# A change to a kernel

A Trainium2 kernel in Tile. Each change is traced through the code before it is run; then its result is given, and at the end why.

## The inputs

From the reference program:

~~~python
D_MODEL = 1024
BATCH = 1
SEQ = 512
DEPTH = 1
HEAD_DIM = 64
HEADS_PER_GROUP = 4
ATTN_PAIRS = ((128, 1), (512, 4), (2048, 16))
N_GROUPS = 3
N_ATTN_HEADS = N_GROUPS * HEADS_PER_GROUP
ATTN_WIDTH = N_ATTN_HEADS * HEAD_DIM
ATTN_OUT_WIDTH = HEADS_PER_GROUP * HEAD_DIM
ATTN_BLOCK = 128
ALIBI_MAX_EXP = 8.0
CONF_WIDTH = 768
CONF_KERNEL = 31
SC_WIDTH = 768
SC_KERNEL = 3
N_BRANCHES = 3
D_FF = 2816
FFN_KERNEL = 3
NORM_EPS = 1e-6
IN_WIDTHS = (ATTN_WIDTH, ATTN_WIDTH, ATTN_WIDTH, CONF_WIDTH, CONF_WIDTH, SC_WIDTH, SC_WIDTH, SC_WIDTH, N_BRANCHES * D_MODEL)
IN_WIDTH = 3 * ATTN_WIDTH + 2 * CONF_WIDTH + 3 * SC_WIDTH + N_BRANCHES * D_MODEL
kernel_name = 'hybrid_dilated_attn_conformer_shortconv_block'
_first_inputs = setup_inputs
_narrow_inputs = setup_inputs
~~~

The reference program's inputs, by name, type and shape:

~~~text
x: float32 [1, 512, 1024]
norm1_g: float32 [1, 1024]
w_in: float32 [1, 1024, 9216]
conf_dw_w: float32 [1, 31, 768]
conf_dw_b: float32 [1, 768]
conf_ln_g: float32 [1, 768]
conf_ln_b: float32 [1, 768]
w_conf_out: float32 [1, 768, 1024]
sc_dw_w: float32 [1, 3, 768]
w_sc_out: float32 [1, 768, 1024]
w_attn_out: float32 [1, 256, 1024]
w_o: float32 [1, 1024, 1024]
norm2_g: float32 [1, 1024]
w_up: float32 [1, 1024, 5632]
ffn_dw_w: float32 [1, 3, 5632]
w_down: float32 [1, 2816, 1024]
final_g: float32 [1024]
~~~

## The kernel

This version passes the check below.

~~~python
from collections import deque
from contextlib import ExitStack
import numpy as np
import concourse.bass as bass
import concourse.tile as tile
from concourse import mybir
from concourse._compat import with_exitstack
F32 = mybir.dt.float32
F32R = mybir.dt.float32r
AF = mybir.ActivationFunctionType
ALU = mybir.AluOpType
AX = mybir.AxisListType
P = 128
D = 1024
S = 512
KD = D // P
HEADS = 4
HD = 64
CONF = 768
KC = CONF // P
CONF_K = 31
DFF = 2816
KF = DFF // P
EPS = 1e-6
NEG = -1e30
N_HEADS_ALL = 12
UNIT = 8
N_UNITS = 1280
QUAD = ("r11", "s1", "s2", "r12", "s3", "s4", "r22")
MID = 1
WARM, WIDE = 16, 256
EVERY = 1
RAW = 3
KEEP = 3
CONV = 1.4
GAP = 2
BUSY, FREE = 2.4, 2.7
QFREE = 1.4
G1, G2 = 0, 8
CW = 16
CB = CW + KC * CONF_K
LG = CB + KC
LB = LG + KC
SW = LB + KC
FW = SW + KC * 3
NPAR = FW + 2 * KF * 3
BRANCHES = (("w_sc_out", 2, KC), ("w_attn_out", 0, 2), ("w_conf_out", 1, KC))
def quad_units(name, pairs):
    return [(name, 2 * i + odd, p[f]) for f, odd in ((0, 0), (0, 1), (1, 0), (1, 1)) for p in pairs for i in range(KD // 2)]
def plan():
    steps = [("n", c) for c in range(54)]
    c = 54
    for name, _, n in BRANCHES:
        for q in range(2):
            steps += [(kind, c) for kind in QUAD]
            c += 4
            if name == "w_sc_out":
                continue
            steps += [("n", c + i) for i in range(n // 2)]
            c += n // 2
    steps += [("n", i) for i in range(c, N_UNITS // UNIT)]
    return steps
def weight_units():
    aw = CONF // P
    a0, g0 = 18, 18 + aw
    b0, c0, x0 = 30, 36, 42
    gate0 = 48
    u = []
    for j in range(KC):
        for k in range(KD):
            u += [("w_in", k, a0 + j), ("w_in", k, g0 + j)]
    for g in range(3):
        for m in (0, 6):
            for p in range(2):
                u += [("w_in", k, m + 2 * g + p) for k in range(KD)]
        if g == 0:
            for k in range(KD):
                u += [("w_in", k, 12 + p) for p in range(2)]
    for k in range(KD):
        u += [("w_in", k, 14 + p) for p in range(4)]
    for j in range(KC):
        for m in (c0, x0, b0):
            u += [("w_in", k, m + j) for k in range(KD)]
    u += [("w_sc_out", k, j) for j in range(KD) for k in range(KC)]
    for name, br, n in BRANCHES:
        for q in range(2):
            c = gate0 + br * KD + 4 * q
            u += quad_units("w_in", [(c, c + 1), (c + 2, c + 3)])
            u += [(name, k, 4 * q + i) for i in range(4) for k in range(n)] if name != "w_sc_out" else []
    for j in range(KD):
        u += [("w_o", k, j) for k in range(KD)]
    for j in range(KF):
        for m in (j, KF + j):
            u += [("w_up", k, m) for k in range(KD)]
    for k in range(KF):
        u += [("w_down", k, c) for c in range(KD)]
    assert len(u) == N_UNITS
    return u
def score_bias():
    slopes = np.exp2(-8.0 * np.arange(1, N_HEADS_ALL + 1, dtype=np.float32) / np.float32(N_HEADS_ALL)).astype(np.float32)
    i = np.arange(P)
    out = np.zeros((4, P, 512), np.float32)
    q, k = i[:, None], np.arange(256)[None, :]
    steps = q + P - k
    ok = (steps >= 0) & (steps <= 128)
    for p in range(2):
        for h in range(2):
            b = np.where(ok, -(slopes[2 * p + h] * steps.astype(np.float32)), np.float32(NEG))
            out[p, :, h * 256 : (h + 1) * 256] = b
    s1 = i[:, None] - i[None, :]
    s2 = s1 // 4
    ok1 = (s1 >= 0) & (s1 <= 128)
    ok2 = (s1 >= 0) & (s2 <= 128) & (s1 % 4 == 0)
    for p in range(2):
        for h in range(2):
            b1 = np.where(ok1, -(slopes[4 + 2 * p + h] * (s1 * 4).astype(np.float32)), np.float32(NEG))
            b2 = np.where(ok2, -(slopes[8 + 2 * p + h] * (s2 * 16).astype(np.float32)), np.float32(NEG))
            out[2 + p, :, h * 256 : h * 256 + 128] = b1
            out[2 + p, :, h * 256 + 128 : (h + 1) * 256] = b2
    return out
def selector():
    s = np.zeros((4, 256), np.float32)
    for h in range(4):
        s[h, (h // 2) * 128 + (h % 2) * 64 : (h // 2) * 128 + (h % 2) * 64 + 64] = 1.0
    return s
@with_exitstack
def trunk(ctx: ExitStack, tc: tile.TileContext, xT, wts, par, bias, sel, ident, fg, out):
    nc = tc.nc
    cp = ctx.enter_context(tc.tile_pool(name="cp", bufs=1))
    wp = ctx.enter_context(tc.tile_pool(name="wp", bufs=3))
    tp = ctx.enter_context(tc.tile_pool(name="tp", bufs=49))
    ap = ctx.enter_context(tc.tile_pool(name="ap", bufs=KC))
    sp = ctx.enter_context(tc.tile_pool(name="sp", bufs=2))
    kp = ctx.enter_context(tc.tile_pool(name="kp", bufs=8))
    psum = ctx.enter_context(ExitStack())
    banks = {}
    def share(**kinds):
        psum.close()
        for n, bufs in kinds.items():
            banks[n] = psum.enter_context(tc.tile_pool(name=f"{n}{bufs}", bufs=bufs, space=bass.MemoryType.PSUM))
    share(ps=8)
    V, A, T = nc.vector, nc.scalar, nc.tensor
    def t512(dt=F32, name="t"):
        return tp.tile([P, S], dt, tag="t", name=name)
    def long_tile(name):
        return ap.tile([P, S + CONF_K - 1], F32, tag="ap", name=name)
    def ps512(name="ps"):
        return banks["ps"].tile([P, 512], F32, tag="ps", name=name)
    steps = plan()
    chunks = {}
    w32s = {}
    quarters = {}
    anchor = [None]
    def w_tile(c, name):
        return wp.tile([P, UNIT * P], F32, tag="w32", name=f"{name}_{c}", bufs=W32)
    def w_load(c, i, load=((0, UNIT * P),)):
        if c not in w32s:
            w32s[c] = w_tile(c, "w32")
        for a, b in load:
            nc.sync.dma_start(w32s[c][:, a:b], wts[i][:, a:b])
        return w32s[c]
    def w_source(c):
        kind, i = steps[c]
        if c in w32s:
            return
        if kind == "n":
            w_load(c, i)
            return
        def quarter(n):
            t = w_tile(c, n)
            nc.sync.dma_start(t, wts[i + ("r11", "r12", "r21", "r22").index(n)])
            quarters[i, n] = t
            return t
        q = lambda n: quarters[i, n]
        sub = lambda o, a, b: V.tensor_tensor(out=o, in0=a, in1=b, op=ALU.subtract)
        if kind in ("r11", "r12"):
            t = quarter(kind)
        elif kind == "s1":
            a, b = quarter("r21"), quarter("r22")
            t = quarters[i, "s"] = w_tile(c, "s")
            nc.gpsimd.tensor_tensor(out=t, in0=a, in1=b, op=ALU.add)
        elif kind == "s2":
            t = q("s")
            sub(t, t, q("r11"))
        elif kind == "s3":
            t = q("r11")
            nc.gpsimd.tensor_tensor(out=t, in0=t, in1=q("r21"), op=ALU.subtract)
        elif kind == "s4":
            t = q("r12")
            sub(t, t, q("s"))
        else:
            t = q("r22")
        w32s[c] = t
    def w_parts(c):
        if c not in chunks:
            chunks[c] = tuple(wp.tile([P, UNIT * P], F32R, tag="w" + n, name=f"w{n}_{c}", bufs=WB) for n in ("hi", "lo"))
        return chunks[c]
    def w_split(c, s):
        hi, lo = (q[:, s] for q in w_parts(c))
        A.copy(hi, w32s[c][:, s])
        anchor[0] = V.tensor_tensor(out=lo, in0=w32s[c][:, s], in1=hi.bitcast(F32), op=ALU.subtract).ins
    WB = 4
    W32 = 6
    AHEAD = 2
    state = {"step": 0, "block": 0, "prepped": 0}
    def ahead(c):
        while state["prepped"] <= min(c + AHEAD, len(steps) - 1):
            p = state["prepped"]
            w_source(p)
            with ExitStack() as order:
                if p == 2:
                    for q in last:
                        order.enter_context(tc.issue_after(q))
                w_split(p, slice(0, UNIT * P))
            if p + 1 < len(steps):
                w_source(p + 1)
            state["prepped"] += 1
    def take(n=1):
        c, o = state["step"], state["block"]
        assert o + n <= UNIT
        ahead(c)
        state["block"] = (o + n) % UNIT
        state["step"] += (o + n) // UNIT
        hi, lo = chunks[c]
        return hi[:, o * P : (o + n) * P], lo[:, o * P : (o + n) * P]
    def mm3(ps, w, x, first, last):
        T.matmul(ps, w[0], x[0], start=first, stop=False)
        T.matmul(ps, w[0], x[1], start=False, stop=False)
        T.matmul(ps, w[1], x[0], start=False, stop=last)
    zero = cp.tile([P, WIDE], F32R, name="zero")
    V.memset(zero.bitcast(F32), 0.0)
    warm = ps512("warm")
    for _ in range(WARM):
        T.matmul(warm[:, :WIDE], zero[:, :P], zero, start=True, stop=True)
    ones32 = cp.tile([P, P], F32, name="ones32")
    V.memset(ones32, 1.0)
    ones = cp.tile([P, P], F32R, name="ones")
    A.copy(ones, ones32)
    par_sb = cp.tile([P, NPAR], F32, name="par_sb")
    def pc(i):
        return par_sb[:, i : i + 1]
    xts = [t512(name=f"xT{k}") for k in range(KD)]
    w_load(0, 0, ((0, 256),))
    nc.sync.dma_start(xts[0], xT[0])
    nc.sync.dma_start(par_sb[:, :CW], par[:, :CW])
    w_load(0, 0, ((256, 1024),))
    for k in range(1, 4):
        nc.sync.dma_start(xts[k], xT[k])
    for h in range(2):
        w_load(1, 1, ((h * 512, h * 512 + 512),))
        for k in range(4 + 2 * h, 6 + 2 * h):
            nc.sync.dma_start(xts[k], xT[k])
    nc.sync.dma_start(par_sb[:, CW:], par[:, CW:])
    state["prepped"] = 2
    ident_sb = cp.tile([P, P], F32, name="ident_sb")
    sel32 = cp.tile([4, 256], F32, name="sel32")
    sel_sb = cp.tile([4, 256], F32R, name="sel_sb")
    last = []
    def split(src, name, hi_scale=None, into=None):
        hi, lo = into or (t512(F32R, name + "h"), t512(F32R, name + "l"))
        if hi_scale is None:
            A.copy(hi, src)
            V.tensor_tensor(out=lo, in0=src, in1=hi.bitcast(F32), op=ALU.subtract)
        else:
            a = A.activation(hi, src, AF.Copy, scale=hi_scale)
            b = V.scalar_tensor_tensor(out=lo, in0=src, scalar=hi_scale, in1=hi.bitcast(F32), op0=ALU.mult, op1=ALU.subtract)
            last[:] = [a.ins, b.ins]
        return hi, lo
    def tt(out, a, b, op):
        V.tensor_tensor(out=out, in0=a, in1=b, op=op)
    def sumup(parts, name):
        acc = t512(name=name + "acc")
        tt(acc, parts[0], parts[1], ALU.add)
        for q in parts[2:]:
            tt(acc, acc, q, ALU.add)
        return split(acc, name + "s")
    def colsum(hi, lo, name):
        ps = ps512(name + "ps")
        T.matmul(ps, ones, hi, start=True, stop=False)
        T.matmul(ps, ones, lo, start=False, stop=True)
        return ps
    def rsqrt_of(ps, n, name):
        a = t512(name=name + "a")
        V.tensor_scalar(out=a, in0=ps, scalar1=1.0 / n, scalar2=EPS, op0=ALU.mult, op1=ALU.add)
        y = t512(name=name + "y")
        A.activation(y, a, AF.Sqrt)
        r = t512(name=name + "r")
        V.reciprocal(out=r, in_=y)
        A.activation(y, r, AF.Square)
        V.scalar_tensor_tensor(out=y, in0=y, scalar=-0.5, in1=a, op0=ALU.mult, op1=ALU.mult)
        V.scalar_tensor_tensor(out=r, in0=y, scalar=1.5, in1=r, op0=ALU.add, op1=ALU.mult)
        return r
    class Queue:
        def __init__(self):
            self.q = deque()
        def add(self, fn, cost=0.7):
            self.q.append((cost, fn))
        credit = 0.0
        def run(self, budget):
            self.credit += budget
            while self.q and self.credit > 0:
                cost, fn = self.q.popleft()
                with tc.issue_after(anchor[0]):
                    fn()
                self.credit -= cost
        def drain(self):
            self.run(1e9)
    due = {}
    now = [0]
    starts = deque()
    def later(n, fn):
        due.setdefault(now[0] + n, []).append(fn)
    def slot():
        slot_(0)
    def slot_(free):
        now[0] += 1
        for fn in due.pop(now[0], ()):
            fn()
        if starts and now[0] % EVERY == 0:
            starts.popleft()()
        conv.run(free or (BUSY if due else FREE))
    xg = []
    for k in range(KD):
        with ExitStack() as order:
            for q in last:
                order.enter_context(tc.issue_after(q))
            w_split(k // 4, slice(k % 4 * 256, (k % 4 + 1) * 256))
            xg.append(split(xts[k], f"xg{k}", pc(G1 + k)))
    box = {}
    def squares():
        sq = []
        for k in range(KD):
            q = t512(name=f"sq{k}")
            A.activation(q, xts[k], AF.Square)
            sq.append(q)
        return sumup(sq, "n1")
    def hn_of(k):
        def fn():
            y = t512(name=f"hy{k}")
            V.scalar_tensor_tensor(out=y, in0=xts[k], scalar=pc(G1 + k), in1=box["r1"], op0=ALU.mult, op1=ALU.mult)
            hn[k] = split(y, f"hn{k}")
        return fn
    hn = [None] * KD
    conv = Queue()
    apad = []
    cacc = [None] * KC
    def conf_in(j, between=None):
        pa, pg = ps512(f"pa{j}"), ps512(f"pg{j}")
        for k in range(KD):
            if between and k == MID:
                between()
            wa, wg = take(), take()
            mm3(pa, wa, xg[k], k == 0, k == KD - 1)
            mm3(pg, wg, xg[k], k == 0, k == KD - 1)
        return pa, pg
    def conf_gate(j, pa, pg):
        r1 = box["r1"]
        g = t512(name=f"cg{j}")
        tt(g, pg, r1, ALU.mult)
        A.activation(g, g, AF.Sigmoid)
        a = long_tile(f"ca{j}")
        V.memset(a[:, : CONF_K - 1], 0.0)
        av = a[:, CONF_K - 1 :]
        tt(av, pa, r1, ALU.mult)
        tt(av, av, g, ALU.mult)
        apad.append(a)
    def conv_tasks(j):
        def first():
            cacc[j] = t512(name=f"cc{j}")
            V.tensor_scalar(out=cacc[j], in0=apad[j][:, 0:512], scalar1=pc(CW + j * CONF_K), scalar2=pc(CB + j), op0=ALU.mult, op1=ALU.add)
        def tap(t):
            return lambda: V.scalar_tensor_tensor(
                out=cacc[j], in0=apad[j][:, t : t + 512], scalar=pc(CW + j * CONF_K + t), in1=cacc[j], op0=ALU.mult, op1=ALU.add
            )
        return [first] + [tap(t) for t in range(1, CONF_K)]
    conf = [None] * KC
    def ln_tasks():
        def mean_sum():
            parts = sumup(cacc, "lm")
            later(2, lambda: mean(parts))
        def mean(parts):
            ps = colsum(*parts, "lm")
            box["mu"] = t512(name="mu")
            A.activation(box["mu"], ps, AF.Copy, scale=1.0 / CONF)
            for i in range(2):
                later(1 + i, lambda i=i: centre(i))
        def centre(i):
            for j in range(3 * i, 3 * i + 3):
                tt(cacc[j], cacc[j], box["mu"], ALU.subtract)
                q = t512(name=f"lq{j}")
                A.activation(q, cacc[j], AF.Square)
                box[f"lq{j}"] = q
            if i == 1:
                later(1, var_sum)
        def var_sum():
            parts = sumup([box[f"lq{j}"] for j in range(KC)], "lv")
            later(2, lambda: var(parts))
        def var(parts):
            box["lr"] = rsqrt_of(colsum(*parts, "lv"), CONF, "lv")
            for i in range(2):
                later(1 + i, lambda i=i: done(i))
        def done(i):
            for j in range(3 * i, 3 * i + 3):
                tt(cacc[j], cacc[j], box["lr"], ALU.mult)
                y = t512(name=f"cy{j}")
                A.activation(y, cacc[j], AF.Silu, scale=pc(LG + j), bias=pc(LB + j))
                conf[j] = split(y, f"cf{j}")
        conv.add(mean_sum, 5)
    def perm(ap):
        return ap.rearrange("p (i c) -> p c i", c=4)
    def qk_tile(name, permuted):
        ps = ps512(name)
        for k in range(KD):
            mm3(ps, take(), hn[k], k == 0, k == KD - 1)
        hi, lo = t512(F32R, name + "h"), t512(F32R, name + "l")
        if permuted:
            v4 = lambda t: t.rearrange("p (c i) -> p c i", c=4)
            A.copy(v4(hi), perm(ps))
            tt(v4(lo), perm(ps), v4(hi.bitcast(F32)), ALU.subtract)
        else:
            A.copy(hi, ps)
            tt(lo, ps, hi.bitcast(F32), ALU.subtract)
        return hi, lo
    def k_blocks(name):
        hi, lo = (kp.tile([P, 1024], F32R, tag="kb", name=name + n) for n in "hl")
        v = lambda q, h: q[h * HD : (h + 1) * HD].rearrange("p (t h i) -> p t h i", t=4, h=2)
        for q in (hi, lo):
            for h in range(2):
                nc.gpsimd.memset(v(q.bitcast(F32), h)[:, :, 1 - h], 0.0)
        ps = ps512(name)
        for k in range(KD):
            mm3(ps, take(), hn[k], k == 0, k == KD - 1)
        for h in range(2):
            src = perm(ps[h * HD : (h + 1) * HD])
            A.copy(v(hi, h)[:, :, h], src)
            tt(v(lo, h)[:, :, h], src, v(hi.bitcast(F32), h)[:, :, h], ALU.subtract)
        return hi, lo
    vt = {}
    U = {}
    stats = {}
    def v_tiles(s, n):
        pss = [ps512(f"pv{s}{t}") for t in range(4)]
        for k in range(KD):
            wh, wl = take(n // P)
            for t in range(4):
                if s == 0:
                    xh, xl = (q[:, t * P : (t + 1) * P] for q in hn[k])
                else:
                    xh, xl = (perm(q)[:, t] for q in hn[k])
                o = pss[t][:, :n]
                T.matmul(o, xh, wh, start=k == 0, stop=False)
                T.matmul(o, xl, wh, start=False, stop=False)
                T.matmul(o, xh, wl, start=False, stop=k == KD - 1)
            if k % (2 if s else 4) == 1 and k < KD - 1:
                slot()
        for t in range(4):
            ps = pss[t]
            hi, lo = t512(F32R, f"v{s}{t}h"), t512(F32R, f"v{s}{t}l")
            A.copy(hi[:, :n], ps[:, :n])
            tt(lo[:, :n], ps[:, :n], hi[:, :n].bitcast(F32), ALU.subtract)
            vt[s, t] = (hi, lo)
        slot()
    def block(s, t, p, qk, nm, l):
        n = 128 if (s == 0 and t == 0) else 256
        sc = t512(name=f"sc{s}{t}{p}")
        scv = sc[:, : 2 * n].rearrange("p (h k) -> p h k", h=2)
        bv = bias_sb[2 * s + p].rearrange("p (h k) -> p h k", h=2)[:, :, 256 - n :]
        qs = slice(t * P, (t + 1) * P)
        def scores(o, x, y):
            T.matmul(o, x[0], y[0], start=True, stop=False)
            T.matmul(o, x[0], y[1], start=False, stop=False)
            T.matmul(o, x[1], y[0], start=False, stop=True)
        if s == 0:
            q, k = qk[0]
            ks = slice(max(t - 1, 0) * P, (t + 1) * P)
            for h in range(2):
                ps = ps512(f"psc{s}{t}{p}{h}")
                rows = slice(h * HD, (h + 1) * HD)
                scores(ps[:, :n], [x[rows, qs] for x in q[p]], [x[rows, ks] for x in k[p]])
                V.scalar_tensor_tensor(out=scv[:, h], in0=ps[:, :n], scalar=HD**-0.5, in1=bv[:, h], op0=ALU.mult, op1=ALU.add)
        else:
            ps = ps512(f"psc{s}{t}{p}")
            for g, (q, k) in enumerate(qk):
                o = ps.rearrange("p (h g i) -> p g h i", h=2, g=2)[:, g]
                scores(o, [x[:, qs] for x in q[p]], [x[:, t * 256 : (t + 1) * 256] for x in k[p]])
            V.scalar_tensor_tensor(out=sc, in0=ps, scalar=HD**-0.5, in1=bias_sb[2 * s + p], op0=ALU.mult, op1=ALU.add)
        c0 = t * 4 + p * 2
        V.tensor_reduce(out=nm[:, c0 : c0 + 2], in_=scv, op=ALU.max, axis=AX.X, negate=True)
        for h in range(2):
            A.activation(scv[:, h], scv[:, h], AF.Exp, bias=nm[:, c0 + h : c0 + h + 1], accum_out=l[:, c0 + h : c0 + h + 1])
        later(GAP, lambda: block_t(s, t, p, n, sc, scv))
    def block_t(s, t, p, n, sc, scv):
        pt = ps512(f"pt{s}{t}{p}")
        nb = n // P
        for h in range(2):
            for b in range(nb):
                T.transpose(pt[:, (b * 2 + h) * P : (b * 2 + h + 1) * P], scv[:, h, b * P : (b + 1) * P], ident_sb)
        w = nb * 256
        hi, lo = t512(F32R, f"pth{s}{t}{p}"), t512(F32R, f"ptl{s}{t}{p}")
        A.copy(hi[:, :w], pt[:, :w])
        tt(lo[:, :w], pt[:, :w], hi[:, :w].bitcast(F32), ALU.subtract)
        later(1, lambda: block_v(s, t, p, nb, hi, lo))
    def block_v(s, t, p, nb, hi, lo):
        po = ps512(f"po{s}{t}{p}")
        for b in range(nb):
            if s == 0:
                vv, co = vt[0, max(t - 1, 0) + b], p * P
            else:
                vv, co = vt[1, t], b * 256 + p * P
            vh, vl = (q[:, co : co + P] for q in vv)
            bs = slice(b * 256, (b + 1) * 256)
            T.matmul(po[:, :256], vh, hi[:, bs], start=b == 0, stop=False)
            T.matmul(po[:, :256], vh, lo[:, bs], start=False, stop=False)
            T.matmul(po[:, :256], vl, hi[:, bs], start=False, stop=b == nb - 1)
        for h in range(2):
            rows = slice(h * HD, (h + 1) * HD)
            if s == 0:
                A.copy(U[s, p][rows, t * P : (t + 1) * P], po[rows, h * P : (h + 1) * P])
            else:
                A.copy(perm(U[s, p][rows])[:, t], po[rows, h * P : (h + 1) * P])
        if (s, t, p) == (1, 3, 1):
            later(1, combine_rows)
    def attn_tasks(s, qk):
        nm = sp.tile([P, 16], F32, tag=f"nm{s}", name=f"nm{s}")
        l = sp.tile([P, 16], F32, tag=f"l{s}", name=f"l{s}")
        stats[s] = (nm, l)
        for p in range(2):
            U[s, p] = t512(name=f"U{s}{p}")
        for t in range(4):
            for p in range(2):
                starts.append(lambda t=t, p=p: block(s, t, p, qk, nm, l))
    oT = [None, None]
    def combine_rows():
        rows = {}
        for i, nm in enumerate(("m", "l")):
            for s in range(2):
                ps = ps512(f"st{nm}{s}")
                for t in range(4):
                    T.transpose(ps[0:4, t * P : (t + 1) * P], stats[s][i][:, t * 4 : (t + 1) * 4], ident_sb)
                r = t512(name=f"row{nm}{s}")[0:4]
                if s == 0:
                    A.copy(r, ps[0:4])
                else:
                    A.copy(perm(r), ps[0:4].rearrange("p (c i) -> p c i", c=4))
                rows[nm, s] = r
        mn = t512(name="mn")[0:4]
        tt(mn, rows["m", 0], rows["m", 1], ALU.min)
        e = {}
        den = t512(name="den")[0:4]
        for s in range(2):
            d = rows["m", s]
            tt(d, mn, d, ALU.subtract)
            A.activation(d, d, AF.Exp)
            e[s] = d
            tt(rows["l", s], rows["l", s], d, ALU.mult)
        tt(den, rows["l", 0], rows["l", 1], ALU.add)
        V.reciprocal(out=den, in_=den)
        f = {}
        for s in range(2):
            tt(e[s], e[s], den, ALU.mult)
            hi, lo = t512(F32R, f"fh{s}")[0:4], t512(F32R, f"fl{s}")[0:4]
            A.copy(hi, e[s])
            tt(lo, e[s], hi.bitcast(F32), ALU.subtract)
            f[s] = (hi, lo)
        for p in range(2):
            later(3 + p, lambda p=p: combine_out(f, p))
    def combine_out(f, p):
        if True:
            for s in range(2):
                ps = ps512(f"F{s}{p}")
                T.matmul(ps, sel_sb[:, p * P : (p + 1) * P], f[s][0], start=True, stop=False)
                T.matmul(ps, sel_sb[:, p * P : (p + 1) * P], f[s][1], start=False, stop=True)
                tt(U[s, p], ps, U[s, p], ALU.mult)
            tt(U[0, p], U[0, p], U[1, p], ALU.add)
            oT[p] = split(U[0, p], f"oT{p}")
    short = [None] * KC
    def sc_in(j):
        pt = []
        for n in "cxb":
            ps = ps512(f"p{n}{j}")
            for k in range(KD):
                mm3(ps, take(), hn[k], k == 0, k == KD - 1)
            slot()
            pt.append(ps)
            if n == "c":
                c = t512(name=f"sc_c{j}")
                A.copy(c, ps)
            elif n == "x":
                tt(c, ps, c, ALU.mult)
                y = t512(name=f"sc_y{j}")
                A.activation(y, c, AF.Copy, scale=pc(SW + 3 * j + 2))
                for t in (1, 0):
                    d = 2 - t
                    V.scalar_tensor_tensor(
                        out=y[:, d:], in0=c[:, : 512 - d], scalar=pc(SW + 3 * j + t), in1=y[:, d:], op0=ALU.mult, op1=ALU.add
                    )
            else:
                tt(y, ps, y, ALU.mult)
                short[j] = split(y, f"sh{j}")
    HALF = S // 2
    def x_sums(y, k):
        x = {n: tuple(q[:, h * HALF : (h + 1) * HALF] for q in hn[2 * k + i]) for n, i, h in (("b11", 0, 0), ("b21", 1, 0), ("b22", 1, 1))}
        b11, b12, b21, b22 = (y[i][:, h * HALF : (h + 1) * HALF] for i in range(2) for h in range(2))
        hi, lo = (kp.tile([P, 4 * HALF], F32R, tag="kb", name=f"xs{k}{n}") for n in "hl")
        G = nc.gpsimd
        for g in range(2):
            t = t512(name=f"xt{k}{g}")
            u, v = t[:, :HALF], t[:, HALF:]
            if g == 0:
                G.tensor_tensor(out=u, in0=b12, in1=b11, op=ALU.subtract)
                G.tensor_tensor(out=v, in0=b22, in1=u, op=ALU.subtract)
                t2 = v
            else:
                G.tensor_tensor(out=u, in0=b22, in1=b12, op=ALU.subtract)
                G.tensor_tensor(out=v, in0=b21, in1=t2, op=ALU.subtract)
            o = slice(g * S, (g + 1) * S)
            A.copy(hi[:, o], t)
            G.tensor_tensor(out=lo[:, o], in0=t, in1=hi[:, o].bitcast(F32), op=ALU.subtract)
        for i, n in enumerate(("t1", "t2", "t3", "t4")):
            x[n] = tuple(q[:, i * HALF : (i + 1) * HALF] for q in (hi, lo))
        return x
    def hn_sums(k):
        y = []
        for i in range(2):
            t = t512(name=f"hs{k}{i}")
            hi, lo = hn[2 * k + i]
            nc.gpsimd.tensor_tensor(out=t, in0=hi.bitcast(F32), in1=lo.bitcast(F32), op=ALU.add)
            y.append(t)
        xs[k] = x_sums(y, k)
    xs = [None] * (KD // 2)
    def quad(x, name, done):
        def product(bank, n, fresh=False):
            assert state["block"] == 0
            c = state["step"]
            ahead(c)
            state["step"] += 1
            hi, lo = chunks[c]
            for p in range(2):
                o = bank[:, p * HALF : (p + 1) * HALF]
                for k in range(KD // 2):
                    b = slice((p * 4 + k) * P, (p * 4 + k + 1) * P)
                    xh, xl = x[k][n]
                    T.matmul(o, hi[:, b], xh, start=fresh and p == k == 0, stop=False, skip_group_check=True)
                    T.matmul(o, hi[:, b], xl, start=False, stop=False, skip_group_check=True)
                    T.matmul(o, lo[:, b], xh, start=False, stop=k == KD // 2 - 1, skip_group_check=True)
        a = ps512(name + "a")
        product(a, "b11", True)
        b = banks["qb"].tile([P, S], F32, tag="qb", name=name + "b")
        if not box.get("marked"):
            T.matmul(b, zero[:, :P], hn[0][0], start=True, stop=True)
            box["marked"] = True
        A.copy(b, a)
        c = banks["qc"].tile([P, S], F32, tag="qc", name=name + "c")
        product(c, "t1", True)
        p5 = t512(name=name + "p")
        A.copy(p5, c)
        slot_(QFREE)
        product(b, "t2")
        tt(c, b, p5, ALU.add)
        product(a, "b21")
        done(0, 0, a)
        slot_(QFREE)
        product(b, "t3")
        tt(p5, b, p5, ALU.add)
        done(1, 1, p5)
        product(c, "b22")
        done(0, 1, c)
        slot_(QFREE)
        product(b, "t4")
        done(1, 0, b)
    got = {}
    def factors():
        box["r1"] = rsqrt_of(colsum(*parts, "n1"), D, "n1")
        for i in range(2):
            conf_gate(i, *got[i])
    for j in range(KC):
        got[j] = conf_in(j, factors if j == 2 else None)
        if j == 0:
            parts = squares()
        if j < 2:
            continue
        conf_gate(j, *got[j])
        for k in {2: (0, 1), 3: (2, 3, 4), 4: (5, 6, 7), 5: ()}[j]:
            hn_of(k)()
        if j % 2 == 1:
            for i in (0, 2) if j == 3 else (4,):
                for a, b in zip(conv_tasks(i), conv_tasks(i + 1)):
                    conv.add(a)
                    conv.add(b)
        conv.run(CONV)
    ln_tasks()
    nc.sync.dma_start(ident_sb, ident)
    nc.sync.dma_start(sel32, sel)
    A.copy(sel_sb, sel32)
    bias_sb = []
    for i in range(4):
        t = t512(name=f"bias{i}")
        nc.sync.dma_start(t, bias[i])
        bias_sb.append(t)
    def qk_pair(g):
        out = []
        for m in "qk":
            o = []
            for p in range(2):
                o.append(k_blocks(f"kb{g}{p}") if m == "k" and g else qk_tile(f"{m}{g}{p}", g > 0))
                slot()
            out.append(o)
        return out
    qk0 = qk_pair(0)
    v_tiles(0, 256)
    attn_tasks(0, [qk0])
    qk12 = [qk_pair(1), qk_pair(2)]
    v_tiles(1, 512)
    attn_tasks(1, qk12)
    for j in range(KC):
        sc_in(j)
        if j >= 3:
            hn_sums(j - 3)
    mixed = [None] * KD
    def gates(q, br):
        g = [[t512(name=f"sg{q}{br}{p}{f}") for f in range(2)] for p in range(2)]
        def done(f, h, src):
            for p in range(2):
                A.activation(g[p][f][:, h * HALF : (h + 1) * HALF], src[:, p * HALF : (p + 1) * HALF], AF.Sigmoid)
        quad(xs, f"gt{q}{br}", done)
        return [g[p][f] for p in range(2) for f in range(2)]
    def merge(j, br, g):
        ps = ps512(f"mo{j}{br}")
        x = {0: oT, 1: conf, 2: short}[br]
        assert None not in x
        for k in range(len(x)):
            mm3(ps, take(), x[k], k == 0, k == len(x) - 1)
        if g is None:
            mixed[j] = t512(name=f"mx{j}")
            A.copy(mixed[j], ps)
            return
        tt(g, ps, g, ALU.mult)
        if True:
            tt(mixed[j], mixed[j], g, ALU.add)
        if br == BRANCHES[-1][1]:
            mixed[j] = split(mixed[j], f"mx{j}")
    for j in range(KD):
        merge(j, 2, None)
        slot()
        if j == 1:
            hn_sums(KD // 2 - 1)
    share(ps=6, qb=1, qc=1)
    def scale(q, g):
        for i in range(4):
            nc.gpsimd.tensor_tensor(out=mixed[4 * q + i], in0=mixed[4 * q + i], in1=g[i], op=ALU.mult)
    for name, br, n in BRANCHES:
        for q in range(2):
            g = gates(q, br)
            slot()
            if br == 2:
                later(1, lambda q=q, g=g: scale(q, g))
                continue
            for i in range(4):
                merge(4 * q + i, br, g[i])
                if n > 2:
                    slot()
    assert not due
    xr = []
    for k in range(KD):
        t = t512(name=f"xr{k}")
        nc.sync.dma_start(t, xT[k])
        xr.append(t)
    xg2 = []
    sq2 = []
    x1 = []
    for j in range(KD):
        ps = ps512(f"wo{j}")
        for k in range(KD):
            mm3(ps, take(), mixed[k], k == 0, k == KD - 1)
        tt(xr[j], ps, xr[j], ALU.add)
        x1.append(xr[j])
        xg2.append(split(xr[j], f"xh{j}", pc(G2 + j)))
        q = t512(name=f"s2{j}")
        A.activation(q, xr[j], AF.Square)
        sq2.append(q)
        if j == 1:
            acc2 = t512(name="acc2")
            tt(acc2, sq2[0], sq2[1], ALU.add)
        elif j > 1:
            tt(acc2, acc2, q, ALU.add)
    h2 = [None] * KD
    x1t = [[None, None] for _ in range(4)]
    n2s = split(acc2, "n2s")
    def norm2():
        hi, lo = n2s
        ps = ps512("n2ps")
        T.matmul(ps, ones, hi, start=True, stop=False)
        T.matmul(ps, ones, lo, start=False, stop=True)
        box["r2"] = rsqrt_of(ps, D, "n2")
    def h2_of(k):
        y = t512(name=f"h2y{k}")
        V.scalar_tensor_tensor(out=y, in0=x1[k], scalar=pc(G2 + k), in1=box["r2"], op0=ALU.mult, op1=ALU.mult)
        h2[k] = split(y, f"h2{k}")
    def x1_rows(t, hf):
        ps = ps512(f"xt{t}{hf}")
        for i in range(4):
            T.transpose(ps[:, i * P : (i + 1) * P], x1[hf * 4 + i][:, t * P : (t + 1) * P], ident_sb)
        o = t512(name=f"x1t{t}{hf}")
        A.copy(o, ps)
        x1t[t][hf] = o
    ff = [None] * KF
    def up_mm(j, m, x):
        ps = ps512(f"up{m}{j}")
        for k in range(KD):
            mm3(ps, take(), x[k], k == 0, k == KD - 1)
        return ps
    def up_conv(j, m, ps, raw):
        w = FW + 3 * (m * KF + j)
        c = t512(name=f"uc{m}{j}")
        if raw:
            u = t512(name=f"uu{m}{j}")
            tt(u, ps, box["r2"], ALU.mult)
            ps = u
        A.activation(c, ps, AF.Copy, scale=pc(w + 2))
        for t in (1, 0):
            d = 2 - t
            V.scalar_tensor_tensor(out=c[:, d:], in0=ps[:, : 512 - d], scalar=pc(w + t), in1=c[:, d:], op0=ALU.mult, op1=ALU.add)
        return c
    def f_split(k):
        if k < 8:
            both = kp.tile([P, 1024], F32R, tag="kb", name=f"fb{k}")
            parts[k] = split(ff[k], None, into=(both[:, :512], both[:, 512:]))
        else:
            parts[k] = split(ff[k], f"fh{k}")
    parts = {}
    for j in range(KF):
        raw = j < RAW
        pss = []
        for m in range(2):
            pss.append(up_mm(j, m, xg2 if raw else h2))
            if j == m == 0:
                norm2()
                for k in range(KD):
                    h2_of(k)
        cs = [up_conv(j, m, pss[m], raw) for m in range(2)]
        A.activation(cs[0], cs[0], AF.Silu)
        f = t512(name=f"ff{j}") if j >= KC else long_tile(f"ff{j}")[:, :S]
        tt(f, cs[0], cs[1], ALU.mult)
        ff[j] = f
        if j == KF - 2:
            for k in range(3):
                f_split(k)
        if RAW <= j < RAW + 8:
            x1_rows((j - RAW) // 2, (j - RAW) % 2)
    fg_sb = [t512(name=f"fg{h}") for h in range(2)]
    for h in range(2):
        nc.sync.dma_start(fg_sb[h], fg[:, h * 512 : (h + 1) * 512].broadcast_to([P, 512]))
    base = state["step"]
    assert state["block"] == 0
    def wd(k):
        ahead(base + k)
        return chunks[base + k]
    acc = {}
    share(ps=8)
    def down(k, t, halves=(0, 1)):
        fh, fl = (q[:, t * P : (t + 1) * P] for q in parts[k])
        for h in halves:
            if k == 0:
                acc[t, h] = ps512(f"dn{t}{h}")
            o = acc[t, h]
            wh, wl = (q[:, h * 512 : (h + 1) * 512] for q in wd(k))
            T.matmul(o, fh, wh, start=k == 0, stop=False)
            T.matmul(o, fl, wh, start=False, stop=False)
            T.matmul(o, fh, wl, start=False, stop=k == KF - 1)
    def rows_of(t, sums):
        a = sp.tile([P, 1], F32, tag="fa", name=f"fa{t}")
        r = sp.tile([P, 1], F32, tag="fr", name=f"fr{t}")
        z = sp.tile([P, 1], F32, tag="fz", name=f"fz{t}")
        tt(a, sums[0], sums[1], ALU.add)
        V.tensor_scalar(out=a, in0=a, scalar1=1.0 / D, scalar2=EPS, op0=ALU.mult, op1=ALU.add)
        A.activation(z, a, AF.Sqrt)
        V.reciprocal(out=r, in_=z)
        tt(z, r, r, ALU.mult)
        V.scalar_tensor_tensor(out=z, in0=z, scalar=-0.5, in1=a, op0=ALU.mult, op1=ALU.mult)
        V.scalar_tensor_tensor(out=r, in0=z, scalar=1.5, in1=r, op0=ALU.add, op1=ALU.mult)
        return r
    def residual(t, h):
        q = x1t[t][h]
        tt(q, acc[t, h], q, ALU.add)
        ss = sp.tile([P, 1], F32, tag=f"ss{h}", name=f"ss{t}{h}")
        junk = t512(name=f"jk{t}{h}")
        A.activation(junk, q, AF.Square, accum_out=ss)
        return ss
    def finish(t, sums):
        y = x1t[t]
        nc.gpsimd.tensor_tensor(out=y[0], in0=y[0], in1=fg_sb[0], op=ALU.mult)
        r = rows_of(t, sums)
        V.scalar_tensor_tensor(out=y[1], in0=y[1], scalar=r, in1=fg_sb[1], op0=ALU.mult, op1=ALU.mult)
        A.activation(y[0], y[0], AF.Copy, scale=r)
        for h in range(2):
            nc.sync.dma_start(out[t * P : (t + 1) * P, h * 512 : (h + 1) * 512], y[h])
    for k in range(3, KF):
        f_split(k)
    for t in ((0, 1), (2, 3)):
        for k in range(2):
            for i in t:
                down(k, i)
    for k in range(2, KF - KEEP):
        for t in range(4):
            down(k, t)
    for t in range(4):
        sums = []
        for h in range(2):
            for k in range(KF - KEEP, KF):
                down(k, t, (h,))
            sums.append(residual(t, h))
        finish(t, sums)
def pack_weights(a):
    mats = {n: a[n][0] for n in ("w_in", "w_conf_out", "w_sc_out", "w_attn_out", "w_o", "w_up", "w_down")}
    units = weight_units()
    out = np.empty((N_UNITS // UNIT, P, UNIT, P), np.float32)
    for i, (m, k, c) in enumerate(units):
        out[i // UNIT, :, i % UNIT, :] = mats[m][k * P : (k + 1) * P, c * P : (c + 1) * P]
    return out.reshape(N_UNITS // UNIT, P, UNIT * P)
def pack_params(a):
    def rows(v):
        return np.asarray(v).reshape(-1, P).T
    def taps(w):
        k, c = w.shape
        return np.transpose(w.reshape(k, c // P, P), (2, 1, 0)).reshape(P, -1)
    cols = [
        rows(a["norm1_g"][0]),
        rows(a["norm2_g"][0]),
        taps(a["conf_dw_w"][0]),
        rows(a["conf_dw_b"][0]),
        rows(a["conf_ln_g"][0]),
        rows(a["conf_ln_b"][0]),
        taps(a["sc_dw_w"][0]),
        taps(a["ffn_dw_w"][0]),
    ]
    return np.ascontiguousarray(np.concatenate(cols, axis=1))
def kernel(**inputs):
    import concourse.bacc as bacc
    from concourse.bass_utils import run_bass_kernel_spmd
    a = {k: np.asarray(v) for k, v in inputs.items()}
    arrays = {
        "xT": np.ascontiguousarray(a["x"][0].T).reshape(KD, P, S),
        "wts": pack_weights(a),
        "par": pack_params(a),
        "bias": score_bias(),
        "sel": selector(),
        "ident": np.eye(P, dtype=np.float32),
        "fg": np.ascontiguousarray(a["final_g"]).reshape(1, D),
    }
    nc = bacc.Bacc("TRN2", target_bir_lowering=False, num_devices=1)
    args = [nc.dram_tensor(n, v.shape, F32, kind="ExternalInput").ap() for n, v in arrays.items()]
    out = nc.dram_tensor("out", (S, D), F32, kind="ExternalOutput").ap()
    with tile.TileContext(nc) as tc:
        trunk(tc, *args, out)
    r = run_bass_kernel_spmd(nc, [arrays], core_ids=[0])
    return r.results[0]["out"].reshape(1, S, D)
~~~

## The check

Each version is built for the chip and then run in the instruction-level simulator with its race detector on. The run must end, and the outputs must be finite and agree with the reference within bounds. A version can fail by a data race, a semaphore race, a deadlock, NaN or inf, wrong values, a read of memory that it has not written, or a refusal by the build. The simulator fills memory that was never written with NaN and refuses most reads of bytes that still belong to an earlier tile. Tile gives a tile its slot at its first write; tiles of one tag take their slots in the order in which the code first writes them, while other ready work may be reordered; a deadlock over slots is found when the kernel is built. The race detector takes semaphore waits and drains, with what follows from them, as order. Queue order serves between TensorE's matmuls and transposes, except in the row-tile case below; on another engine it does not order a compute instruction's write after an earlier compute instruction's read, whatever the distance. It also counts as data races, when nothing orders them, two engines on one PSUM bank and 32-partition quadrant, reads included; two matmuls from different row tiles of one tiling mode into one bank and quadrant; and two Pool instructions in which different Q7 cores both read or both write the same 16 partitions, the cores being counted from each operand's start partition. A wait on an engine's compute instruction covers its earlier compute instructions. Most reads of SBUF or PSUM bytes last written under another tensor's name are refused, padding included.

## Change 1, to the kernel above

~~~diff
--- before.py
+++ after.py
@@ -32,10 +32,10 @@
 EVERY = 1
 RAW = 3
 KEEP = 3
-CONV = 1.4
+CONV = 2.2
 GAP = 2
-BUSY, FREE = 2.4, 2.7
-QFREE = 1.4
+BUSY, FREE = 3.2, 3.7
+QFREE = 0.7
 G1, G2 = 0, 8
 CW = 16
 CB = CW + KC * CONF_K
@@ -178,13 +178,13 @@
         elif kind == "s1":
             a, b = quarter("r21"), quarter("r22")
             t = quarters[i, "s"] = w_tile(c, "s")
-            nc.gpsimd.tensor_tensor(out=t, in0=a, in1=b, op=ALU.add)
+            V.tensor_tensor(out=t, in0=a, in1=b, op=ALU.add)
         elif kind == "s2":
             t = q("s")
             sub(t, t, q("r11"))
         elif kind == "s3":
             t = q("r11")
-            nc.gpsimd.tensor_tensor(out=t, in0=t, in1=q("r21"), op=ALU.subtract)
+            sub(t, t, q("r21"))
         elif kind == "s4":
             t = q("r12")
             sub(t, t, q("s"))
@@ -195,13 +195,20 @@
         if c not in chunks:
             chunks[c] = tuple(wp.tile([P, UNIT * P], F32R, tag="w" + n, name=f"w{n}_{c}", bufs=WB) for n in ("hi", "lo"))
         return chunks[c]
+    def by_dma(c):
+        return steps[c][0] == "n" and 3 <= c < ADD_UNTIL
     def w_split(c, s):
         hi, lo = (q[:, s] for q in w_parts(c))
         A.copy(hi, w32s[c][:, s])
+        if by_dma(c):
+            anchor[0] = A.activation(lo, hi.bitcast(F32), AF.Copy, scale=-1.0).ins
+            nc.gpsimd.dma_start(lo, wts[steps[c][1]], accum_op=ALU.add)
+            return
         anchor[0] = V.tensor_tensor(out=lo, in0=w32s[c][:, s], in1=hi.bitcast(F32), op=ALU.subtract).ins
     WB = 4
     W32 = 6
-    AHEAD = 2
+    AHEAD = 3
+    ADD_UNTIL = steps.index(("n", 160 - 22 - 44 - 8)) + 8
     state = {"step": 0, "block": 0, "prepped": 0}
     def ahead(c):
         while state["prepped"] <= min(c + AHEAD, len(steps) - 1):
@@ -602,7 +609,7 @@
         x = {n: tuple(q[:, h * HALF : (h + 1) * HALF] for q in hn[2 * k + i]) for n, i, h in (("b11", 0, 0), ("b21", 1, 0), ("b22", 1, 1))}
         b11, b12, b21, b22 = (y[i][:, h * HALF : (h + 1) * HALF] for i in range(2) for h in range(2))
         hi, lo = (kp.tile([P, 4 * HALF], F32R, tag="kb", name=f"xs{k}{n}") for n in "hl")
-        G = nc.gpsimd
+        G = V
         for g in range(2):
             t = t512(name=f"xt{k}{g}")
             u, v = t[:, :HALF], t[:, HALF:]
@@ -624,7 +631,7 @@
         for i in range(2):
             t = t512(name=f"hs{k}{i}")
             hi, lo = hn[2 * k + i]
-            nc.gpsimd.tensor_tensor(out=t, in0=hi.bitcast(F32), in1=lo.bitcast(F32), op=ALU.add)
+            tt(t, hi.bitcast(F32), lo.bitcast(F32), ALU.add)
             y.append(t)
         xs[k] = x_sums(y, k)
     xs = [None] * (KD // 2)
@@ -747,7 +754,7 @@
     share(ps=6, qb=1, qc=1)
     def scale(q, g):
         for i in range(4):
-            nc.gpsimd.tensor_tensor(out=mixed[4 * q + i], in0=mixed[4 * q + i], in1=g[i], op=ALU.mult)
+            tt(mixed[4 * q + i], mixed[4 * q + i], g[i], ALU.mult)
     for name, br, n in BRANCHES:
         for q in range(2):
             g = gates(q, br)
~~~

### Trace

1. The hunks, in order.
- `CONV` 2.2, `BUSY, FREE` 3.2/3.7, `QFREE` 0.7: budgets of `conv.run`. They move the trace position of the conv taps and `mean_sum`, and so the lifetimes of tag `t` tiles.
- `s1`, `s3`: add and subtract on tag `w32` move from GpSimd to VectorE.
- `by_dma` and the new branch in `w_split`: ScalarE writes `lo = -hi`, then a GpSimd DMA accumulates `wts[i]` into `lo` (F32R, tag `wlo`). `anchor[0]` becomes a ScalarE instruction.
- `AHEAD` 3: touches tags `whi`, `wlo` (`WB = 4`) and `w32` (`W32 = 6`). `ADD_UNTIL` is new.
- `x_sums`, `hn_sums`, `scale`: GpSimd ops move to VectorE (tags `t`, `kb`).

2. The step list. Steps 0..53 are `n`. `w_sc_out` adds two quads at steps 54..60 and 61..67 (c = 62). `w_attn_out` adds a quad plus one `n` twice, steps 68..83 (c = 72). `w_conf_out` adds a quad plus three `n` twice, steps 84..103 (c = 86). `("n", 86)` is step 104, so `ADD_UNTIL` = 112. `by_dma` holds for `n` steps 3..111. For all of these `s` is `slice(0, UNIT * P)`, so `lo` is [128, 1024] and matches `wts[i]`. Steps 0 and 1, split in 256-column pieces, stay on the old path.

3. Is the accumulating DMA legal? The Trainium skill, "DMA: Bandwidth & Descriptors", states that accumulate and cast both belong to the GpSimd queue, and that a float32r destination always casts. It is issued from `nc.gpsimd`. It forbids accumulate together with transpose, which is absent here. Whether cast and accumulate may be combined, the Trainium skill does not say; this stays an open risk of refusal. The same page warns that an accumulate loses writes that land beside it. Here `lo` is written by the `A.activation` first, read and written by the DMA second, and read by matmuls third; all are accesses of one Tile tile, so each is a tracked dependency. The value is `w - hi`, equal to the old subtraction.

4. Does `AHEAD = 3` fit `WB = 4`? `ahead(c)` prepares up to c+3, so chunks c..c+3 are live, four slots. Chunk c+3 takes the slot of c-1. `take` calls `ahead(c)` at the first block of c, after every matmul on c-1 is traced: in `conf_in` the pair `take(), take()` never straddles a chunk, since 8 blocks are four pairs. In `wd(k)`, `down(1, ·)` prepares base+4, which needs the slot of base+0, and base+0 is still read by `down(0, 2)` and `down(0, 3)`. Those matmuls need `parts[0]` and free PSUM banks (eight `acc` tiles, `ps=8`), not base+4, so the split of base+4 can wait. The last chunks base+18..21 fit in four slots. No cycle on `whi`/`wlo`.

5. Does `w32` with six slots hold? `ahead` runs `w_source(p + 1)` after splitting p. For the quad at steps 54..60, call the tiles A = r11, B = r21, C = r22, S = s, D = r12.
- Source 54: A. Source 55: B, C, S. Source 56: `sub(S, S, A)`, which follows split 55.
- Source 57: D. Live: A, B, C, S, D.
- Source 58: `sub(A, A, B)` frees B. Split 58 frees A.
- Source 59: `sub(D, D, S)` frees S. Splits 59 and 60 free D and C.
- Source 61 (A') is traced after split 60; source 62 (B', C', S') after split 61.
The order among `w32` accesses is the same as before; only its position against the matmuls moves. A' needs a slot freed by w32 of step 53 or B, both independent of later work. S' needs at worst split 59, which needs the `whi` slot of chunk 55, freed by `product(c, "t1", True)`. Split 59 is traced in `ahead(56)`, after that product. Every wait points backward in the trace.

6. `if p == 2` and `last`. `state["prepped"] = 2`, so the first `take` (c = 0) prepares 2 and 3 at once. Split 2 is ordered after `last`, the `xg7` split. Step 3 is `by_dma`. Chunks 0..3 fill four slots. `w_source(4)` loads the fifth `w32` tile. No shortage.

7. Trace timing of the conv queue. It holds 6×31 tasks at cost 0.7 = 130.2, plus `mean_sum` at 5. `conv.run(CONV)` runs for j = 2..5; `credit` accrues even on an empty queue, giving 8.8. About 121 remains before `mean_sum`. Slots: `qk_pair(0)` 4, `v_tiles(0)` 3 (k = 1, 5, end), two pairs 8, `v_tiles(1)` 4 (k = 1, 3, 5, end), total 19; `sc_in` 18 more, total 37; `merge` 8, total 45. At 3.2 to 3.7 per slot, roughly 3.4 on average, the taps end near slot 35 or 36. Before the change, at about 2.5, they ended near slot 50, inside the gates. The LayerNorm chain then runs +2 `mean`, +2 `centre`, +1 `var_sum`, +2 `var`, +2 `done`, ending near slot 45. `assert None not in x` for `conf` and `assert not due` hold with room, and `QFREE` acts on an empty queue.

8. Does the earlier chain overflow the 49 slots of tag `t`? Attention group 1 starts at slot 20, its blocks run 20..27, `block_v(1,3,1)` at 30, `combine_rows` at 31, `combine_out` at 34 and 35. After slot 35 the q tiles, `vt`, `bias_sb` and rows are dead. Live near slot 38..41: `hn` 16, `cacc` 6, `short` 12, `oT` 4 = 38; `mixed` 1 to 4; `mu` 1 and `lq` 6. That gives 49 at most, with `var_sum` adding acc, hi, lo as `lq` tiles free. With `mean_sum` at 35: `centre` at 38 and 39, `var_sum` at 40 with `mixed` 0..2, count 38+3+6 = 47, acc 48; `hn_sums(3)` at slot 39 briefly takes 2 + 2 tiles, on top of 38+2+1+6 = 47, reaching 51 if all coexist. `mu` dies after `centre(1)`, giving 46 + hs0, hs1, xt0 = 49, and `xt1` is written while `xt0` (t2) and both `y` are still read: 50. If `centre(1)` falls at slot 40 instead, only three `lq` live: 38+2+1+3+4 = 48, which fits.

9. The slot of `mean_sum` decides this. `BUSY` applies when `due` is non-empty after the start. Slots 1..7 free: 25.9. Group 0 blocks start at 8..15, `due` busy through 17: 32.0. Slots 18, 19 free: 7.4. Slots 20..34 busy (35 is pending until popped): 48.0. Sum with 8.8: 122.1 after slot 34. Slot 35: 125.8; 36: 129.5; 37: 133.2. `mean_sum` pops once credit exceeds 130.2, so at slot 37. Then `mean` 39, `centre` 40 and 41, `var_sum` 42, `var` 44, `done` 45 and 46. This corrects step 8: `hn_sums(3)` after slot 39 sees 38+2+`mu`+4 = 45.

10. Later counts. At slot 42: 38 + `mixed` 0..4 (5) + `lq` 6 = 49, with `short` still live until `merge(7)`. `mu` has died. `var_sum` needs `lvacc` as the 50th tile. A recount at slot 41: `mixed` 0..3 = 4, 42 with the base, `mu` 43, `lq` six gives 49; `mu` frees, 48; `merge(4)` 49. `lvacc` then finds no slot. Is another tile held or free? `xts`, `xg`, `r1`, `U`, `bias` and the lm parts are dead, so 49 are truly live: `hn` 16, `cacc` 6, `short` 12, `oT` 4, `mixed` 5, `lq` 6. `lq` frees only through `tt(acc, parts[0], parts[1])`, which writes `lvacc`. `short` frees after the matmuls of merges 5..7; those write PSUM (`ps=8`) and need chunks, and take no `t` slot themselves. That path needs chunks 52 and 53, already prepared, and `issue_after` does not bind `later` tasks. Whether the shortage resolves by reordering is left open.

11. The moves to VectorE. All operands are in SBUF and start at partition 0; VectorE already writes F32R `lo` tiles in `split`. In-place forms overlap exactly.

12. Weighing. The slot pinch at `lvacc` is left open. The riskiest new access is the accumulating DMA into `lo`, ordered behind `A.activation(lo, hi.bitcast(F32), AF.Copy, scale=-1.0)`; a refusal of cast with accumulate is possible but not shown. No fault is certain, so the forecast is a pass.

Verdict before the run: it passes the check (chance of passing: 57 in 100).

### Result

The version deadlocked.

~~~text
DeadlockException: Deadlock detected!
Tile q21l_1397 (needed by I-1399, InstTensorTensor from kernel.py::277) is waiting for a slot of tag 't' of pool 'tp' (bufs=49); all of that tag's slots are held by U00_1040, U01_1041, bias0_719, bias1_721, bias2_723, bias3_725, cc0_541, cc1_543, cc2_1217, cc3_1219, hn0h_442, hn0l_443, hn1h_448, hn1l_449, hn2h_525, hn2l_526, hn3h_531, hn3l_532, hn4h_537, hn4l_538, hn5h_623, hn5l_624, hn6h_629, hn6l_630, hn7h_635, hn7l_636, k00h_842, k00l_843, k01h_883, k01l_884, q00h_759, q00l_760, q01h_800, q01l_801, q10h_1074, q10l_1075, q11h_1129, q11l_1130, q20h_1326, q20l_1327, q21h_1396, v00h_1017, v00l_ [cut]
Tile w32_35_1863 (needed by I-1864, InstDMACopy from kernel.py::160) is waiting for a slot of tag 'w32' of pool 'wp' (bufs=6); all of that tag's slots are held by w32_29_1527, w32_30_1603, w32_31_1656, w32_32_1710, w32_33_1755, w32_34_1812.
Tile whi_29_1598 (needed by I-1600, InstTensorCopy from kernel.py::202) is waiting for a slot of tag 'whi' of pool 'wp' (bufs=4); all of that tag's slots are held by whi_25_1295, whi_26_1365, whi_27_1444, whi_28_1522.
If the tiles on a line above must be live at the same time, raise bufs= for their tag or give some of them another tag.
  line 960, in kernel: with tile.TileContext(nc) as tc:
~~~

## Trying a fix

`q21l` waits on tag `t`. The printed holders count 41, `cc2` and `cc3` among them; the cut part likely lists the rest of `v00` to `v03`, eight tiles, making 49. `v00` is freed by `block_v(0, 1, 1)` at slot 14, whose `pth` and `ptl` are first written after `q21l`: a cycle. Tasks of `cc0`, `cc1` cost 62 × 0.7 = 43.4. The new budgets give 8.8 + 25.9 + 3 × 3.2 = 44.3, opening `cc2` at slot 10; the old ones reach 43.7 at slot 15. A repair can delay that opening to slot 15. Old BUSY and FREE with `CONV` 2.2 reach 44.5 at slot 14, leaving 48 live before two more transposes' tiles; one more buffer is also too few. Both budget lines are the fault. The `w32` and `whi` waits likely follow from the stall.

~~~diff
--- before.py
+++ after.py
@@ -33,7 +33,7 @@
 RAW = 3
 KEEP = 3
-CONV = 2.2
+CONV = 1.4
 GAP = 2
-BUSY, FREE = 3.2, 3.7
+BUSY, FREE = 2.4, 2.7
 QFREE = 0.7
 G1, G2 = 0, 8
~~~

`cc2` and `cc3` open at slot 15, after `block_t(0, 2, 1)` is traced, so `v00` and `v01` can be freed and about 46 tiles stay live. `QFREE` 0.7 now matters: credit is 119.6 at slot 45 and passes 130.2 at slot 55, so `done` ends at 64, before the first conformer merge after slot 65. Remaining risks are tag `t` during that later LayerNorm chain, and the accumulating DMA and `AHEAD` 3, which the deadlock hid. A pass is likelier. Chance of passing: 73 in 100.

The patched version passed the check.

The run confirms the build's ordering and the values in the simulator, not the chip, where it was not run. "The printed holders count 41" is false: `v00h` makes 42 in full, `v00l` is printed with its number cut off, and the six others are inferred from the code. The patch cures the fault, giving up the raised `CONV`, `BUSY` and `FREE`. "`cc2` and `cc3` open at slot 15" holds for `cc2` alone: the credit left there is 0.3, so `cc3` opens at slot 16. The counts of 48 and about 46 live tiles are too high, because they keep `q00` and `k00` past `block(0, 3, 0)` at slot 14, and the 46 also keeps `q01` and `k01` past `block(0, 3, 1)` at slot 15. So "Both budget lines are the fault" is not shown. By the code, the raised `BUSY` and `FREE` alone reach 44.3 at slot 11, still before `q21l`, but the raised `CONV` alone opens the pair only at slot 14, after `q21l`. Neither was run alone, and taking back `CONV` may not have been needed. Queueing the `conv_tasks(2)` pair later is another place.

## Why change 1 failed

The deciding rule is Tile's: tiles of one tag are first written in code order, so a later tile whose readers would free a slot cannot go ahead of the one that waits. The `sc`, `pth` and `ptl` tiles already written were no obstacle, since their remaining readers write only PSUM and can run ahead. The last scores on `q00` and `k00` also write only PSUM, but their banks come in code order after the `po` tile of `block_v(0, 1, 1)`, which needs the `pth` tile behind `q21l`. Before the change the conv credit was 36.5 at slot 12, under 43.4, so the second `cacc` pair was not yet open and `q21l` was the 48th tile.

On a chip. The build stops while the instructions are being ordered, so no program exists and nothing reaches a chip.

The trace in hindsight. Step 1 noted that the budgets move "the lifetimes of tag `t` tiles", but step 8 began counting with "After slot 35 the q tiles, `vt`, `bias_sb` and rows are dead." Slots 8 to 15 were not counted. Step 7 followed where the taps end, leaving unchecked where each `cacc` pair begins, although step 9's own sums reach the second pair at slot 10. So step 12's "No fault is certain" is false.

The slot numbers of step 9 recount correctly. The `lvacc` pinch of step 10 was not run with the raised budgets: the build stops earlier, and in the patched version `mean_sum` comes at slot 55 by the code, after the `short` tiles are dead. Step 7's "`QFREE` acts on an empty queue" fits the raised budgets and no longer holds in the patched version. The accumulating DMA doubted in step 3 stands unchanged in the patched version, which settles the build and the simulator, not the chip.

To carry over. When a change raises the budgets of a deferred task queue, find the slot at which each task that allocates a long-lived tile now fires, and recount the shared tag's live tiles at every later allocation, not only where the queue ends.
